# A change to a kernel

A Trainium2 kernel in Tile for eight cores. Each change is traced through the code before it is run; then its result is given, and at the end why.

## The inputs

From the reference program:

~~~python
D_MODEL = 1024
BATCH = 1
SEQ = 1024
DEPTH = 1
CHUNK = 64
Q_BLOCK = 128
PLE_DIM = 256
DEEPNORM_ALPHA = (2 * DEPTH) ** 0.25
DEEPNORM_BETA = (8 * DEPTH) ** -0.25
LN_EPS = 1e-5
RMS_EPS = 1e-6
MIX_WIDTH = D_MODEL
HEAD_DIM = 64
POOL_WIDTH = MIX_WIDTH // 4
POOL_GROUPS = 4
POOL_GROUP_DIM = POOL_WIDTH // POOL_GROUPS
POOL_WINDOWS = (2, 4, 8, 16)
SSD_WIDTH = 3 * MIX_WIDTH // 8
SSD_HEADS = SSD_WIDTH // HEAD_DIM
SSD_GROUPS = 2
SSD_STATE = 128
SSD_CONV = 4
SSD_XBC_WIDTH = SSD_WIDTH + 2 * SSD_GROUPS * SSD_STATE
SB_WIDTH = MIX_WIDTH - POOL_WIDTH - SSD_WIDTH
SB_HEADS = SB_WIDTH // HEAD_DIM
COL_POOL = 0
COL_Z = COL_POOL + POOL_WIDTH
COL_XBC = COL_Z + SSD_WIDTH
COL_DT = COL_XBC + SSD_XBC_WIDTH
COL_Q = COL_DT + SSD_HEADS
COL_K = COL_Q + SB_WIDTH
COL_V = COL_K + SB_WIDTH
IN_COLS = COL_V + SB_WIDTH
D_FF = ((8 * D_MODEL // 3 + 255) // 256) * 256
FFN_CONV = 3
kernel_name = 'hybrid_pool_ssd_stickbreak_deepnorm_trunk'
~~~

The reference program's inputs, by name, type and shape, before any split over the cores:

~~~text
x: bfloat16 [1, 1024, 1024]
p: bfloat16 [1, 1, 1024, 256]
w_in: bfloat16 [1, 1024, 2694]
pool_w: bfloat16 [1, 4, 64, 64]
pool_scale: bfloat16 [1, 256]
ssd_conv_w: bfloat16 [1, 4, 896]
ssd_conv_b: bfloat16 [1, 896]
ssd_dt_bias: bfloat16 [1, 6]
ssd_a_log: bfloat16 [1, 6]
ssd_d: bfloat16 [1, 6]
ssd_norm_w: bfloat16 [1, 384]
w_out: bfloat16 [1, 1024, 1024]
ln1_g: bfloat16 [1, 1024]
ln1_b: bfloat16 [1, 1024]
ffn_w_up: bfloat16 [1, 1024, 5632]
ffn_conv_w: bfloat16 [1, 3, 5632]
ffn_conv_b: bfloat16 [1, 5632]
ffn_w_down: bfloat16 [1, 2816, 1024]
ln2_g: bfloat16 [1, 1024]
ln2_b: bfloat16 [1, 1024]
ple_w_gate: bfloat16 [1, 1024, 1024]
ple_w_proj: bfloat16 [1, 256, 1024]
~~~

## The kernel

This version passes the check below. Parts that the changes do not touch are left out, as marked.

~~~python
from contextlib import ExitStack
import concourse.bass as bass
import concourse.tile as tile
from concourse import mybir
BF = mybir.dt.bfloat16
F32 = mybir.dt.float32
ACT = mybir.ActivationFunctionType
OP = mybir.AluOpType
GROUPS = [list(range(8))]
ALPHA = 2.0 ** 0.25
NEG = -1.0e30
DEP = mybir.DependencyInfo(mybir.DependencyClass.Sync, mybir.DependencyReason.DATA)
_DUMP = ()
def input_shard_spec():
    return {}
def kernel(tc, ins, outs):
    nc = tc.nc
    es = ExitStack()
    ds = bass.ds
    pid_s = nc.sync.partition_id()
    pid_v = nc.vector.partition_id()
    pid_a = nc.scalar.partition_id()
    cst = es.enter_context(tc.sbuf_pool(name="cst", bufs=1))
    wts = es.enter_context(tc.sbuf_pool(name="wts", bufs=1))
    dmp = [0]
    def dump(name, ap, parts=128):
        if name not in _DUMP:
            return
        n = 1
        for d in ap.shape[1:]:
            n *= d
        t = cst.tile([128, 1024], BF, name="dump")
        nc.vector.memset(t[:], 0.0)
        dst = t[0:parts, 0:n]
        names = "abcd"[: len(ap.shape) - 1]
        if len(names) > 1:
            kw = {c: ap.shape[i + 1] for i, c in enumerate(names)}
            dst = dst.rearrange("p (%s) -> p %s" % (" ".join(names), " ".join(names)), **kw)
        nc.vector.tensor_copy(dst, ap)
        nc.sync.dma_start(out=outs[0][0, dmp[0] * 128:(dmp[0] + 1) * 128, :], in_=t[:])
        dmp[0] += 1
    def exchange(out_ap, in_ap, repeat=None, rearrange=None, stream=None):
        with tc.collective(replica_groups=GROUPS, shared_outs=[out_ap], sems=1, stream=stream) as cc:
            inc = cc.remote_dma_broadcast_einops(
                out_ap, in_ap, remote_sem=cc.sems[0], repeat=repeat, rearrange=rearrange)
            cc.wait_inc(cc.sems[0], inc, acquire=[out_ap])
    def after(inst, *earlier):
        for e in earlier:
            tc.add_manual_dep(inst.ins, e.ins.name, DEP, reason="load order")
    pre = []
    def load(out, in_, *gates, depth=3):
        d = nc.sync.dma_start(out=out, in_=in_)
        after(d, *gates)
        if len(pre) >= depth:
            after(d, pre[-depth])
        pre.append(d)
        return d
    x = ins["x"][0]
    win = ins["w_in"][0].rearrange("(k p) c -> p k c", p=128)
    xkv = cst.tile([128, 1024], BF, name="xkv")
    xtok = cst.tile([128, 1024], BF, name="xtok")
    xhal = cst.tile([32, 1024], BF, name="xhal")
    ms = ExitStack()
    ET = mybir.EngineType
    ms.enter_context(tc.manual_schedule(engines={ET.PE, ET.Activation, ET.DVE, ET.Pool, ET.SP}))
    mx = ExitStack()
    mxp = mx.enter_context(tc.sbuf_pool(name="mxp", bufs=1))
    wi = ExitStack()
    wip = wi.enter_context(tc.sbuf_pool(name="wip", bufs=1, side="right"))
    wxa = wip.tile([128, 8, 512], BF, name="wxa")
    wxb = wip.tile([128, 8, 384], BF, name="wxb")
    wdt = wip.tile([128, 8, 6], BF, name="wdt")
    wk = wip.tile([128, 8, 384], BF, name="wk")
    wv = wip.tile([128, 8, 384], BF, name="wv")
    wq = wip.tile([128, 8, 384], BF, name="wq")
    wp = wip.tile([128, 8, 256], BF, name="wp")
    dg = wip.tile([128, 28, 128], BF, name="dg", tag="dgz")
    prmc = cst.tile([28, 128], BF, name="prmc")
    prm = cst.tile([21, 128], BF, name="prm")
    cbr = cst.tile([1, 896], BF, name="cbr")
    hp = cst.tile([128, 3, 6], BF, name="hp")
    pwb = cst.tile([128, 2, 128], BF, name="pwb")
    rows = lambda h: h[:].flatten().rearrange("(t p) -> t p", p=128)
    mhalf = cst.tile([128, 2], F32, name="mhalf")
    nc.vector.memset(mhalf[:], -0.5)
    warm = cst.tile([128, 2], F32, name="warm")
# ... lines 87 to 91 left out
    nc.scalar.dma_start(out=cbr[:], in_=ins["ssd_conv_b"][0:1, :])
    nc.sync.dma_start(out=wxa[:, 0:4, :], in_=win[:, 0:4, 640:1152])
    nc.sync.dma_start(out=xtok[0:64, :], in_=x[ds(pid_s * 64, 64), :])
    nc.sync.dma_start(out=xtok[64:128, :], in_=x[ds(pid_s * 64 + 512, 64), :])
    nc.sync.dma_start(out=xhal[0:16, :], in_=x[ds((pid_s * 64 + 1008) % 1024, 16), :])
    nc.sync.dma_start(out=xhal[16:32, :], in_=x[ds(pid_s * 64 + 496, 16), :])
    nc.sync.dma_start(out=wxa[:, 4:8, :], in_=win[:, 4:8, 640:1152])
    nc.sync.dma_start(out=wxb[:], in_=win[:, :, 1152:1536])
    nc.sync.dma_start(out=xkv[:], in_=x[ds(pid_s * 128, 128), :])
    nc.sync.dma_start(out=wk[:], in_=win[:, :, 1926:2310])
    nc.sync.dma_start(out=wv[:], in_=win[:, :, 2310:2694])
    nc.sync.dma_start(out=wq[:], in_=win[:, :, 1542:1926])
    nc.sync.dma_start(out=hp[:, 2, :], in_=ins["ssd_d"][0].partition_broadcast(128))
    nc.sync.dma_start(out=prm[0:2, :], in_=rows(ins["pool_scale"]))
    nc.sync.dma_start(out=prm[2:5, :], in_=rows(ins["ssd_norm_w"]))
    nc.sync.dma_start(out=prm[5:13, :], in_=rows(ins["ln1_g"]))
    nc.sync.dma_start(out=prm[13:21, :], in_=rows(ins["ln1_b"]))
    wrm = mxp.tile([128, 512], BF, name="wrm")
    nc.vector.memset(wrm[:], 0.0)
    ident = cst.tile([128, 128], BF, name="ident")
    nc.gpsimd.memset(ident[:], 1.0)
    nc.gpsimd.affine_select(out=ident[:], in_=ident[:], compare_op=OP.is_equal, fill=0.0,
                            base=0, pattern=[[-1, 128]], channel_multiplier=1)
    nones = cst.tile([128, 128], BF, name="nones")
    nc.vector.memset(nones[:], -1.0)
    ones = cst.tile([128, 128], F32, name="ones")
    nc.vector.memset(ones[:], 1.0)
    ahi = 1.1875
    al = cst.tile([128, 2, 128], BF, name="al")
    for i, v in enumerate((ahi, ALPHA - ahi)):
        nc.gpsimd.tensor_scalar(al[:, i, :], ident[:], v, None, OP.mult)
    hrow = cst.tile([1, 128], BF, name="hrow")
    nc.vector.memset(hrow[:], 0.5)
    blk = cst.tile([128, 2], F32, name="blk")
    nc.vector.memset(blk[:], 0.0)
    nc.vector.memset(blk[0:64, 0:1], 1.0)
    nc.vector.memset(blk[64:128, 1:2], 1.0)
    nzt = cst.tile([128, 8], F32, name="nzt")
    nc.vector.memset(nzt[:], 1.0)
    nc.vector.memset(nzt[:, 0:1], 0.0)
    nz = cst.tile([128, 1], F32, name="nz")
    nc.vector.tensor_copy(nz[:], nzt[:, ds(pid_v, 1)])
    iz = cst.tile([128, 1], F32, name="iz")
    nc.vector.tensor_scalar(iz[:], nz[:], -1.0, 1.0, OP.mult, OP.add)
    qz = mxp.tile([128, 3, 2, 128], BF, name="qz")
    nc.vector.memset(qz[0:64, :, 1, :], 0.0)
    nc.vector.memset(qz[64:128, :, 0, :], 0.0)
    hsend = mxp.tile([128, 8, 2, 48], BF, name="hsend")
    nc.vector.memset(hsend[:, 0, 0, :], 0.0)
    acc3 = mxp.tile([128, 768], BF, name="acc3")
    accv = acc3[:].rearrange("p (h c) -> p h c", c=128)
    nc.vector.memset(accv[:, :, 0:64], 0.0)
    m1 = cst.tile([128, 128], F32, name="m1")
    nc.gpsimd.affine_select(out=m1[:], in_=ones[:], compare_op=OP.is_gt, fill=0.0,
                            base=0, pattern=[[-1, 128]], channel_multiplier=1)
    nc.gpsimd.memset(m1[64:128, 0:64], 0.0)
    m2 = cst.tile([128, 128], F32, name="m2")
    nc.gpsimd.affine_select(out=m2[:], in_=ones[:], compare_op=OP.is_ge, fill=0.0,
                            base=0, pattern=[[1, 128]], channel_multiplier=-1)
    nc.gpsimd.memset(m2[0:64, 64:128], 0.0)
    ngm = cst.tile([128, 128], BF, name="ngm")
    nc.gpsimd.memset(ngm[:], 0.0)
    nc.gpsimd.affine_select(out=ngm[:], in_=ngm[:], compare_op=OP.is_ge, fill=NEG,
                            base=0, pattern=[[1, 128]], channel_multiplier=-1)
    nc.gpsimd.memset(ngm[0:64, 64:128], NEG)
    wtab = cst.tile([128, 896], BF, name="wtab")
    nc.gpsimd.memset(wtab[:], 0.0)
    nc.gpsimd.affine_select(out=wtab[:], in_=wtab[:], compare_op=OP.is_gt, fill=NEG,
                            base=-384, pattern=[[1, 896]], channel_multiplier=-1)
    ntri = cst.tile([128, 128], BF, name="ntri")
# ... lines 162 to 164 left out
    cnt = cst.tile([128, 2, 64], F32, name="cnt")
# ... lines 166 to 172 left out
    psu = pm.enter_context(tc.psum_pool(name="psu", bufs=2))
    psm = pm.enter_context(tc.psum_pool(name="psm", bufs=3))
    pso = pm.enter_context(tc.psum_pool(name="pso", bufs=1))
    def pt(shape, dt=F32, name="m"):
        return psm.tile(shape, dt, name=name, tag="m")
    def spin(n):
        w = psu.tile([128, 512], F32, name="spin", tag="u")
        for i in range(n):
            nc.tensor.matmul(w[:], lhsT=wrm[:, 0:128], rhs=wrm[:], start=True, stop=True)
# ... lines 182 to 185 left out
    pcc = cst.tile([128, 28], F32, name="pcc")
    nc.vector.tensor_copy(pcc[:], pcv[:])
    dg = wip.tile([128, 28, 128], BF, name="dg", tag="dgz")
# ... lines 189 to 195 left out
    xT = mxp.tile([128, 8, 2, 80], BF, name="xT")
# ... lines 197 to 202 left out
    xTm = mxp.tile([128, 8, 128], BF, name="xTm")
# ... lines 204 to 213 left out
    dtr = mxp.tile([128, 6], F32, name="dtr")
    nc.vector.tensor_add(dtr[:], pdt[:], hp[:, 0, :])
    dt = mxp.tile([128, 6], F32, name="dt")
    nc.scalar.activation(dt[:], dtr[:], ACT.Softplus)
    ea_log = mxp.tile([128, 6], F32, name="ea_log")
# ... lines 219 to 222 left out
    adt = mxp.tile([128, 6], F32, name="adt")
    nc.vector.scalar_tensor_tensor(adt[:], dt[:], -1.0, ea_log[:], OP.mult, OP.mult)
    adt2 = mxp.tile([128, 2, 6], F32, name="adt2")
    for b in range(2):
        nc.vector.tensor_scalar(adt2[:, b, :], adt[:], blk[:, b:b + 1], None, OP.mult)
    adtM = mxp.tile([128, 6, 128], F32, name="adtM", tag="adtM")
    nc.gpsimd.tensor_tensor(adtM[:], m2[:].unsqueeze(1).to_broadcast([128, 6, 128]),
                            adt[:].unsqueeze(2).to_broadcast([128, 6, 128]), OP.mult)
    inv = cst.tile([128, 2, 2, 64], F32, name="inv")
    for t in range(2):
        for hf in range(2):
            w = float((2, 4, 8, 16)[2 * t + hf])
            s = slice(64 * hf, 64 * hf + 64)
            nc.vector.tensor_scalar_min(cnt[s, t, :], cnt[s, t, :], w)
            nc.vector.memset(inv[s, t, :, :], 1.0 / w)
    icnt = cst.tile([128, 2, 64], F32, name="icnt")
    nc.vector.reciprocal(icnt[:], cnt[:])
    nc.vector.tensor_sub(icnt[:], icnt[:], inv[:, :, 0, :])
    nc.vector.scalar_tensor_tensor(inv[:, :, 0, :], icnt[:], iz[:], inv[:, :, 0, :], OP.mult, OP.add)
    u = mxp.tile([128, 7, 2, 67], BF, name="u")
    for t0, eng in ((0, nc.scalar.copy), (3, nc.vector.tensor_copy), (6, nc.scalar.copy)):
        nt = min(3, 7 - t0)
        pxb = pt([128, 3, 2, 67])
        for i in range(nt):
            t = t0 + i
            wx = wxa[:, :, t * 128:(t + 1) * 128] if t < 4 else wxb[:, :, t * 128 - 512:t * 128 - 384]
            for k in range(8):
                nc.tensor.matmul(pxb[:, i, :, :], lhsT=wx[:, k, :], rhs=xT[:, k, :, 13:80],
                                 start=k == 0, stop=k == 7)
        eng(u[:, t0:t0 + nt, :, :], pxb[:, 0:nt, :, :])
    xkT = mxp.tile([128, 8, 128], BF, name="xkT")
    pxk = [psu.tile([128, 4, 128], BF, name="pxk", tag="u") for i in range(2)]
    for k in range(8):
        nc.tensor.transpose(pxk[k // 4][:, k % 4, :], xkv[:, k * 128:(k + 1) * 128], ident[:])
    nc.vector.tensor_copy(xkT[:, 0:4, :], pxk[0][:])
    nc.scalar.copy(xkT[:, 4:8, :], pxk[1][:])
    th = mxp.tile([128, 7, 128], F32, name="th", tag="th")
    xa = mxp.tile([128, 7, 128], BF, name="xa")
    fl = lambda a: a.rearrange("p t c -> p (t c)")
    for t0, t1 in ((0, 4), (4, 7)):
        pc_ = psu.tile([128, 4, 128], F32, name="pconv", tag="u")
        for t in range(t0, t1):
            for j in range(4):
                nc.tensor.matmul(pc_[:, t - t0, :], lhsT=dg[:, j * 7 + t, :], rhs=u[:, t, :, j:j + 64],
                                 start=j == 0, stop=False)
            nc.tensor.matmul(pc_[:, t - t0, :], lhsT=cbr[0:1, t * 128:(t + 1) * 128], rhs=hrow[:], start=False, stop=True)
        nc.scalar.activation(th[:, t0:t1, :], pc_[:, 0:t1 - t0, :], ACT.Tanh)
        nc.vector.scalar_tensor_tensor(fl(xa[:, t0:t1, :]), fl(th[:, t0:t1, :]), 1.0, fl(pc_[:, 0:t1 - t0, :]),
                                       OP.add, OP.mult)
    dump("xa", xa[:])
    kvE = mxp.tile([128, 8, 768], BF, name="kvE")
    srecv = mxp.tile([128, 8, 108], F32, name="srecv")
    hprev = mxp.tile([128, 8, 2, 48], BF, name="hprev")
    ce = ExitStack()
    cc = ce.enter_context(tc.collective(replica_groups=GROUPS, shared_outs=[kvE[:], srecv[:], hprev[:]], sems=3))
    def send(i, out_ap, in_ap, **kw):
        inc = cc.remote_dma_broadcast_einops(out_ap, in_ap, remote_sem=cc.sems[i], **kw)
        cc.wait_inc(cc.sems[i], inc, acquire=[out_ap])
    pk = pt([128, 3, 128])
    for m in range(3):
        for k in range(8):
            nc.tensor.matmul(pk[:, m, :], lhsT=wk[:, k, m * 128:(m + 1) * 128], rhs=xkT[:, k, :],
                             start=k == 0, stop=k == 7)
    kvs = mxp.tile([128, 768], BF, name="kvs")
    ptr = pt([128, 5, 128], BF)
    for t in (3, 4, 0, 1, 2):
        nc.tensor.transpose(ptr[:, t, :], xa[:, t, :], ident[:])
    pdd = pt([128, 4, 6])
    nc.tensor.matmul(pdd[:, 0, :], lhsT=m1[:], rhs=adt[:], start=True, stop=True)
    nc.tensor.matmul(pdd[:, 1, :], lhsT=m2[:], rhs=adt[:], start=True, stop=True)
    nc.tensor.matmul(pdd[:, 2:4, :], lhsT=ones[:], rhs=adt2[:], start=True, stop=True)
    dec = mxp.tile([128, 4, 6], F32, name="dec")
    nc.scalar.activation(dec[:], pdd[:], ACT.Exp)
    tot = dec[:, 2:4, :]
    bch = lambda a: a.unsqueeze(2).to_broadcast([128, 6, 64])
    xst = mxp.tile([128, 6, 64], BF, name="xst")
    nc.vector.tensor_copy(xst[:].rearrange("p h c -> p (h c)"), ptr[:, 0:3, :].rearrange("p t c -> p (t c)"))
    btok = mxp.tile([128, 2, 128], BF, name="btok")
    nc.scalar.copy(btok[:], ptr[:, 3:5, :])
    nc.scalar.copy(kvs[:, 0:384].rearrange("p (m q) -> p m q", m=3), pk[:])
    xdt = mxp.tile([128, 6, 64], BF, name="xdt")
    nc.vector.tensor_tensor(xdt[:], xst[:], bch(dt[:]), OP.mult)
    xdd = mxp.tile([128, 6, 64], BF, name="xdd")
    nc.vector.tensor_tensor(xdd[:], xdt[:], bch(dec[:, 0, :]), OP.mult)
    pcb = pt([128, 2, 128])
    for g in range(2):
        nc.tensor.matmul(pcb[:, g, :], lhsT=xa[:, 3 + g, :], rhs=xa[:, 5 + g, :], start=True, stop=True)
    pv = pt([128, 384])
    for k in range(8):
        nc.tensor.matmul(pv[:], lhsT=xkT[:, k, :], rhs=wv[:, k, :], start=k == 0, stop=k == 7)
    kvd = nc.scalar.copy(kvs[:, 384:768], pv[:])
    ssend = mxp.tile([128, 8, 108], F32, name="ssend")
    nc.vector.tensor_copy(ssend[:, :, 96:108],
                          tot.rearrange("p b h -> p (b h)").unsqueeze(1).to_broadcast([128, 8, 12]))
    for b in range(2):
        pst = pt([128, 384])
        for g in range(2):
            nc.tensor.matmul(pst[:, g * 192:(g + 1) * 192], lhsT=btok[b * 64:b * 64 + 64, g, :],
                             rhs=xdd[b * 64:b * 64 + 64, 3 * g:3 * g + 3, :].rearrange("p h c -> p (h c)"),
                             start=True, stop=True)
        nc.vector.tensor_copy(
            ssend[:, :, b * 48:b * 48 + 48].rearrange("p s (h c) -> p s h c", h=6),
            pst[:].rearrange("p (h s c) -> p s h c", h=6, s=8))
    send(0, kvE[:], kvs[:], repeat="R p f -> S p R f")
    send(1, srecv[:], ssend[:], rearrange="R p S f -> S p R f")
    sst = cc.last_trigger
    cbs = mxp.tile([128, 2, 128], BF, name="cbs")
    nc.vector.tensor_copy(cbs[:], pcb[:])
    pq = pt([128, 3, 128])
    for m in range(3):
        for k in range(8):
            nc.tensor.matmul(pq[:, m, :], lhsT=wq[:, k, m * 128:(m + 1) * 128], rhs=xTm[:, k, :],
                             start=k == 0, stop=k == 7)
    nc.scalar.mul(qz[0:64, :, 0, :], pq[0:64, :, :], 0.125)
    nc.vector.tensor_scalar(qz[64:128, :, 1, :], pq[64:128, :, :], 0.125, None, OP.mult)
    wz = wip.tile([128, 8, 384], BF, name="wz", tag="dgz")
    load(wz[:, 0:4, :], win[:, 0:4, 256:640], sst)
# ... lines 340 to 342 left out
    wo = wts.tile([128, 8, 1024], BF, name="wo")
# ... lines 344 to 346 left out
    wpj = wts.tile([128, 2, 1024], BF, name="wpj")
    for k in range(2):
        load(wpj[:, k, :], ins["ple_w_proj"][0, k * 128:k * 128 + 128, :])
    ptok = cst.tile([128, 256], BF, name="ptok")
    load(ptok[0:64, :], ins["p"][0, 0][ds(pid_s * 64, 64), :])
    load(ptok[64:128, :], ins["p"][0, 0][ds(pid_s * 64 + 512, 64), :])
    wg = wts.tile([128, 8, 1024], BF, name="wg")
# ... lines 354 to 356 left out
    fprm = cst.tile([8, 352], BF, name="fprm")
# ... lines 358 to 363 left out
    wup = wts.tile([128, 8, 2, 352], BF, name="wup")
# ... lines 365 to 368 left out
    E6 = mxp.tile([128, 6, 128], BF, name="E6")
    G6 = mxp.tile([128, 6, 128], BF, name="G6")
# ... lines 371 to 376 left out
    cmask = cst.tile([128, 4, 64], BF, name="cmask")
# ... lines 378 to 382 left out
    xsD = mxp.tile([128, 6, 64], BF, name="xsD")
# ... lines 384 to 386 left out
    pc = cst.tile([128, 21], F32, name="pc")
    nc.vector.tensor_copy(pc[:], pprm[:])
    units = [(7, 6), (5, 4), (3,), (2,), (1,), (0,)]
    def scores(ps, u):
        if len(u) == 2:
            for s, kb in enumerate(u):
# ... lines 393 to 411 left out
    H = lambda L, s: L[:, s * 384:(s + 1) * 384]
# ... lines 413 to 415 left out
    zt = mxp.tile([128, 384], F32, name="zt")
    zg = mxp.tile([128, 384], F32, name="zg")
    u0 = mxp.tile([128, 2, 2, 80], F32, name="u0")
    gp = nc.gpsimd
    pz = pu = None
    for i, un in enumerate(units):
        ps = psu.tile([128, 768], F32, name="ps", tag="u")
        scores(ps, un)
        kept[i] = ps
        L = mxp.tile([128, 768], BF, name="L%d" % i)
        nc.scalar.activation(L[:], ps[:], ACT.Softplus)
        Ls.append(L)
        if i == 1:
            a5 = mxp.tile([128, 384], BF, name="a5")
            nc.vector.tensor_add(a5[:], H(Ls[0], 0), H(Ls[0], 1))
            a4 = mxp.tile([128, 384], BF, name="a4")
# ... lines 432 to 434 left out
            sdec = mxp.tile([128, 6, 8, 16], F32, name="sdec", tag="th")
            ssta = mxp.tile([128, 6, 8, 16], F32, name="ssta", tag="adtM")
            sout = mxp.tile([128, 6, 8, 16], F32, name="sout")
# ... lines 438 to 446 left out
        if 2 <= i < 5:
            nacc = mxp.tile([128, 768], BF, name="acc%d" % (4 - i))
# ... lines 449 to 472 left out
    po = pso.tile([128, 3, 128], F32, name="po")
    def seg(ps, a, b, lhsT, rhs_of):
        c = a
        while c < b:
            e = min(b, (c // 512 + 1) * 512)
            nc.tensor.matmul(ps[:, c:e], lhsT=lhsT, rhs=rhs_of(c, e), start=False, stop=True, skip_group_check=True)
            c = e
    def weights(i):
# ... lines 481 to 483 left out
        else:
            ps = psu.tile([128, 768], F32, name="ps", tag="u")
# ... lines 486 to 494 left out
        W = wpool.tile([128, 768], BF, name="W")
        nc.scalar.activation(W[:], ps[:], ACT.Exp)
        return W
    def values(i, W, first, last):
        un = units[i]
        for h in range(6):
            o = 64 * (h % 2)
            vl = lambda kb: kvE[:, kb, 384 + h * 64:384 + h * 64 + 64]
            def mm(c0, c1, kb, rhs):
                nc.tensor.matmul(po[o:o + 64, h // 2, c0:c1], lhsT=vl(kb), rhs=rhs,
                                 start=first and h < 2, stop=last, skip_group_check=True)
            if len(un) == 2:
                for s, kb in enumerate(un):
                    mm(64, 128, kb, W[:, s * 384 + h * 64:s * 384 + h * 64 + 64])
            else:
                mm(0, 128, un[0], W[:, h * 128:h * 128 + 128])
    mixT = cst.tile([128, 8, 128], BF, name="mixT")
    y1 = mxp.tile([128, 6, 64], F32, name="y1")
    hg = mxp.tile([128, 384], F32, name="hg")
    sq = mxp.tile([128, 384], F32, name="sq")
    ss = mxp.tile([128, 2], F32, name="ss")
    hgn = mxp.tile([128, 384], BF, name="hgn")
    s2 = mxp.tile([128, 2, 2, 80], F32, name="s2")
    s4 = mxp.tile([128, 2, 2, 80], F32, name="s4")
    s8 = mxp.tile([128, 2, 80], F32, name="s8")
    s16 = mxp.tile([128, 2, 80], F32, name="s16")
    pw = mxp.tile([128, 2, 2, 64], F32, name="pw")
    pd = mxp.tile([128, 2, 2, 64], BF, name="pd")
# ... lines 523 to 527 left out
    for t, hf, src in ((0, 0, s2[:, 0]), (0, 1, s4[:, 0]), (1, 0, s8[:]), (1, 1, s16[:])):
# ... lines 529 to 534 left out
    for n, i in enumerate(order):
        Wt[i] = weights(i)
        if n == 0:
            pyd = pt([128, 6, 64])
            for h in range(6):
                nc.tensor.matmul(pyd[:, h, :], lhsT=G6[:, h, :], rhs=xdt[:, h, :], start=h == 0, stop=False, skip_group_check=True)
            nc.tensor.matmul(pyd[:].rearrange("p h c -> p (h c)"), lhsT=ident[:], rhs=xsD[:].rearrange("p h c -> p (h c)"),
                             start=False, stop=True, skip_group_check=True)
        if n == 3:
            pyo = pt([128, 6, 64])
            hpv = hprev[:].rearrange("p r b (h c) -> p b h r c", h=6)
            for b in range(2):
                for h in range(6):
                    nc.tensor.matmul(pyo[b * 64:b * 64 + 64, h, :], lhsT=xa[:, 5 + h // 3, b * 64:b * 64 + 64],
                                     rhs=hpv[:, b, h, :, :], start=True, stop=True, skip_group_check=True)
            nc.vector.tensor_tensor(y1[:], pyo[:], bch(dec[:, 1, :]), OP.mult)
            nc.vector.tensor_tensor(y1[:], y1[:], pyd[:], OP.add)
            dump("y1", y1[:])
            nc.vector.scalar_tensor_tensor(hg[:], y1[:].rearrange("p h c -> p (h c)"), 0.5, zg[:], OP.mult, OP.mult)
            for g in range(2):
                nc.scalar.activation(sq[:, g * 192:(g + 1) * 192], hg[:, g * 192:(g + 1) * 192], ACT.Square,
                                     accum_out=ss[:, g:g + 1])
            nc.vector.tensor_scalar(ss[:], ss[:], 1.0 / 192.0, 1e-6, OP.mult, OP.add)
            gp.tensor_tensor(ss[:], ss[:], mhalf[:], OP.pow)
            for g in range(2):
                nc.vector.tensor_scalar(hgn[:, g * 192:(g + 1) * 192], hg[:, g * 192:(g + 1) * 192], ss[:, g:g + 1],
                                        None, OP.mult)
        if n == 4:
            pmx = pt([128, 2, 128])
            for t in range(2):
                nc.tensor.matmul(pmx[:, t, :], lhsT=pwb[:, t, :], rhs=pd[:, t, :, :].rearrange("p b c -> p (b c)"),
                                 start=True, stop=True)
                nc.vector.tensor_scalar(mixT[:, t, :], pmx[:, t, :], pc[:, t:t + 1], None, OP.mult)
        if n == 5:
            pth = pt([128, 3, 128], BF)
            for t in range(3):
                nc.tensor.transpose(pth[:, t, :], hgn[:, t * 128:(t + 1) * 128], ident[:])
                nc.vector.tensor_scalar(mixT[:, 2 + t, :], pth[:, t, :], pc[:, 2 + t:3 + t], None, OP.mult)
        if n >= 1:
            values(order[n - 1], Wt[order[n - 1]], n == 1, False)
    wi.close()
    ltp = es.enter_context(tc.sbuf_pool(name="ltp", bufs=1, side="right", reuse_waits="tile"))
    bc = ltp.tile([128, 4, 1024], BF, name="bc")
    for i, n in enumerate(("ln1_g", "ln1_b", "ln2_g", "ln2_b")):
        load(bc[:, i, :], ins[n][0].partition_broadcast(128))
    st = cst.tile([128, 2, 6], F32, name="st")
    pwo = [pt([128, 512]) for n in range(2)]
    for n in range(2):
        for i in range(2):
            nc.tensor.matmul(pwo[n][:], lhsT=al[:, i, :], rhs=xtok[:, n * 512:(n + 1) * 512], start=i == 0, stop=False)
    for k in range(5):
        for n in range(2):
            nc.tensor.matmul(pwo[n][:], lhsT=mixT[:, k, :], rhs=wo[:, k, n * 512:(n + 1) * 512], start=False, stop=False)
    values(3, Wt[3], False, True)
    nc.vector.tensor_copy(mixT[:, 5:7, :], po[:, 0:2, :])
    nc.scalar.copy(mixT[:, 7, :], po[:, 2, :])
    dump("mixT", mixT[:])
    for n in range(2):
        for k in range(5, 8):
            nc.tensor.matmul(pwo[n][:], lhsT=mixT[:, k, :], rhs=wo[:, k, n * 512:(n + 1) * 512], start=False, stop=k == 7)
        nc.vector.bn_stats(st[:, n, :], pwo[n][:])
    def ln_scale(st):
        mv = cst.tile([128, 2], F32, name="mv")
        nc.vector.bn_aggr(mv[:], st[:].rearrange("p a b -> p (a b)"))
        rs = cst.tile([128, 1], F32, name="rs")
        nc.vector.tensor_scalar(rs[:], mv[:, 1:2], 1e-5, None, OP.add)
        nc.gpsimd.tensor_tensor(rs[:], rs[:], mhalf[:, 0:1], OP.pow)
        return mv, rs
    pT = cst.tile([128, 2, 128], BF, name="pT")
    pp = pt([128, 2, 128], BF)
    for k in range(2):
        nc.tensor.transpose(pp[:, k, :], ptok[:, k * 128:(k + 1) * 128], ident[:])
    nc.scalar.copy(pT[:], pp[:])
    pj = cst.tile([128, 1024], BF, name="pj")
    ppj = psu.tile([128, 1024], F32, name="ppj", tag="u")
    for n in range(2):
        for k in range(2):
            nc.tensor.matmul(ppj[:, n * 512:(n + 1) * 512], lhsT=pT[:, k, :], rhs=wpj[:, k, n * 512:(n + 1) * 512],
                             start=k == 0, stop=k == 1)
    nc.scalar.copy(pj[:], ppj[:])
    mv, rs = ln_scale(st)
    xh = cst.tile([128, 1024], BF, name="xh")
    x1s = cst.tile([128, 8, 128], BF, name="x1s")
    nmr = cst.tile([128, 1], F32, name="nmr")
    nc.vector.tensor_scalar(xh[:, 0:512], pwo[0][:], mv[:, 0:1], rs[:], OP.subtract, OP.mult)
    nc.vector.scalar_tensor_tensor(nmr[:], mv[:, 0:1], -1.0, rs[:], OP.mult, OP.mult)
    nc.scalar.activation(xh[:, 512:1024], pwo[1][:], ACT.Identity, bias=nmr[:], scale=rs[:])
    for n in range(2):
        for hf in range(2):
            pxh = psu.tile([128, 2, 128], BF, name="pxh", tag="u")
            for i in range(2):
                k = 4 * n + 2 * hf + i
                nc.tensor.transpose(pxh[:, i, :], xh[:, k * 128:(k + 1) * 128], ident[:])
                o, src = x1s[:, k, :], pxh[:, i, :]
                if hf:
                    nc.vector.tensor_scalar(o, src, pc[:, 5 + k:6 + k], pc[:, 13 + k:14 + k], OP.mult, OP.add)
                else:
                    nc.scalar.activation(o, src, ACT.Identity, bias=pc[:, 13 + k:14 + k], scale=pc[:, 5 + k:6 + k])
    dump("x1s", x1s[:])
    ms.close()
    pm.close()
    mx.close()
    fx = es.enter_context(tc.sbuf_pool(name="fx", bufs=1))
    psf = es.enter_context(tc.psum_pool(name="psf", bufs=3))
    psd = es.enter_context(tc.psum_pool(name="psd", bufs=1))
    wdn = [ltp.tile([128, 8, 1024], BF, name="wdn%d" % t) for t in range(2)]
    dsrc = ins["ffn_w_down"][0].rearrange("(r q) c -> r q c", r=8)
    def load_dn(tl, t, *gate):
        n = 128 if t < 2 else 96
        for r in range(0, 8, 2):
            load(tl[0:n, r:r + 2, :], dsrc[r:r + 2, t * 128:t * 128 + n, :].rearrange("r q c -> q r c"),
                 *gate)
    wdn.append(fx.tile([128, 8, 1024], BF, name="wdn2"))
    p1 = psf.tile([128, 3, 8], BF, name="p1", tag="f")
    for t in range(3):
        n = 128 if t < 2 else 96
        nc.tensor.transpose(p1[0:n, t, :], fprm[:, t * 128:t * 128 + n], ident[0:8, 0:8])
    fc = cst.tile([128, 3, 8], F32, name="fc")
    nc.vector.tensor_copy(fc[:, 0:2, :], p1[:, 0:2, :])
    nc.vector.tensor_copy(fc[0:96, 2, :], p1[0:96, 2, :])
    x1E = fx.tile([128, 2, 8, 4, 128], BF, name="x1E", tag="big")
    for b in range(2):
        exchange(x1E[:, b].rearrange("p r k c -> p r (k c)"),
                 x1s[:, 4 * b:4 * b + 4, :].rearrange("p k c -> p (k c)"), repeat="R p f -> S p R f",
                 stream="x1%d" % b)
    x1T = lambda k: x1s[:, k, :]
    sg = fx.tile([128, 1024], F32, name="sg")
    pgt = psf.tile([128, 1024], F32, name="pf", tag="f")
    for n in range(2):
        for k in range(8):
            nc.tensor.matmul(pgt[:, n * 512:(n + 1) * 512], lhsT=x1T(k), rhs=wg[:, k, n * 512:(n + 1) * 512],
                             start=k == 0, stop=k == 7)
    nc.scalar.activation(sg[:], pgt[:], ACT.Tanh, scale=0.5)
    res = fx.tile([128, 1024], F32, name="res")
    nc.vector.scalar_tensor_tensor(res[:], sg[:], 1.0, pj[:], OP.add, OP.mult)
    x1t = fx.tile([128, 1024], F32, name="x1t")
    nc.gpsimd.tensor_tensor(x1t[:], xh[:], bc[:, 0, :], OP.mult)
    nc.gpsimd.tensor_tensor(x1t[:], x1t[:], bc[:, 1, :], OP.add)
    nc.gpsimd.tensor_scalar(x1t[:], x1t[:], ALPHA, None, OP.mult)
    nc.vector.scalar_tensor_tensor(res[:], res[:], 0.5, x1t[:], OP.mult, OP.add)
    cbuf = es.enter_context(tc.sbuf_pool(name="cbuf", bufs=2))
    ffr = []
    for t in range(3):
        n = 128 if t < 2 else 96
        cs = []
        for g in range(2):
            pf = psf.tile([128, 1024], F32, name="pf", tag="f")
            for b in range(2):
                for k in range(8):
                    mm = nc.tensor.matmul(pf[0:n, b * 512:(b + 1) * 512], lhsT=wup[:, k, g, t * 128:t * 128 + n],
                                          rhs=x1E[:, k // 4, :, k % 4, b * 64:(b + 1) * 64], start=k == 0, stop=k == 7)
                    if t == 0 and g == 0 and b == 0 and k == 7:
                        for i in range(3):
                            load_dn(wdn[i], i, mm)
            c = cbuf.tile([128, 1024], F32, name="c%d" % g)
            nc.scalar.activation(c[0:n, :], pf[0:n, :], ACT.Identity, bias=fc[0:n, t, 6 + g:7 + g],
                                 scale=fc[0:n, t, 4 + g:5 + g])
            nc.vector.scalar_tensor_tensor(c[0:n, 1:1024], pf[0:n, 0:1023], fc[0:n, t, 2 + g:3 + g], c[0:n, 1:1024],
                                           OP.mult, OP.add)
            nc.vector.scalar_tensor_tensor(c[0:n, 2:1024], pf[0:n, 0:1022], fc[0:n, t, g:g + 1], c[0:n, 2:1024],
                                           OP.mult, OP.add)
            cs.append(c)
        sl = cbuf.tile([128, 1024], F32, name="sl")
        nc.scalar.activation(sl[0:n, :], cs[0][0:n, :], ACT.Silu)
        asd = fx.tile([128, 8, 2, 64], BF, name="asd%d" % t)
# ... lines 700 to 702 left out
        fr = fx.tile([128, 8, 128], BF, name="ffr%d" % t)
        exchange(fr[0:n], asd[0:n].rearrange("p s b c -> p s (b c)"), rearrange="R p S f -> S p R f",
                 stream="a%d" % t)
        ffr.append(fr)
    pdn = psd.tile([128, 1024], F32, name="pdn")
    for t in range(3):
        n = 128 if t < 2 else 96
        for hf in range(2):
            for r in range(8):
                nc.tensor.matmul(pdn[:, hf * 512:(hf + 1) * 512], lhsT=ffr[t][0:n, r, :],
                                 rhs=wdn[t][0:n, r, hf * 512:(hf + 1) * 512],
                                 start=t == 0 and r == 0, stop=t == 2 and r == 7)
    st2 = cst.tile([128, 2, 6], F32, name="st2")
    for n in range(2):
        s = slice(n * 512, (n + 1) * 512)
        nc.vector.tensor_add(res[:, s], res[:, s], pdn[:, s])
        nc.vector.bn_stats(st2[:, n, :], res[:, s])
    mv, rs = ln_scale(st2)
    fin = fx.tile([128, 1024], BF, name="fin")
    xo = fx.tile([128, 1024], BF, name="xo")
    for n in range(2):
        s = slice(n * 512, (n + 1) * 512)
        nc.vector.tensor_scalar(xo[:, s], res[:, s], mv[:, 0:1], rs[:], OP.subtract, OP.mult)
        nc.vector.tensor_mul(fin[:, s], xo[:, s], bc[:, 2, s])
        nc.vector.tensor_add(fin[:, s], fin[:, s], bc[:, 3, s])
    finE = fx.tile([128, 2, 8, 512], BF, name="finE", tag="big")
    for n in range(2):
        exchange(finE[:, n], fin[:, n * 512:(n + 1) * 512], repeat="R p f -> S p R f", stream="o%d" % n)
        if not _DUMP:
            for b in range(2):
                nc.sync.dma_start(
                    out=outs[0][0, b * 512:(b + 1) * 512, n * 512:(n + 1) * 512].rearrange("(r i) c -> i r c", r=8),
                    in_=finE[b * 64:b * 64 + 64, n])
    es.close()
~~~

## The check

Each version is built for the chip and then run in the instruction-level simulator with its race detector on. The run must end, and the outputs must be finite and agree with the reference within bounds. A version can fail by a data race, a semaphore race, a deadlock, NaN or inf, wrong values, a read of memory that it has not written, or a refusal by the build. The simulator fills memory that was never written with NaN and refuses most reads of bytes that still belong to an earlier tile. Tile gives a tile its slot at its first write; tiles of one tag take their slots in the order in which the code first writes them, while other ready work may be reordered; a deadlock over slots is found when the kernel is built.

## Change 1, to the kernel above

~~~diff
--- before.py
+++ after.py
@@ -2,6 +2,7 @@
 import concourse.bass as bass
 import concourse.tile as tile
 from concourse import mybir
+from concourse.libnrt import CoreAddress, get_dma_mask_from_physical, logical_to_physical_core_id
 BF = mybir.dt.bfloat16
 F32 = mybir.dt.float32
 ACT = mybir.ActivationFunctionType
@@ -120,6 +121,8 @@
     al = cst.tile([128, 2, 128], BF, name="al")
     for i, v in enumerate((ahi, ALPHA - ahi)):
         nc.gpsimd.tensor_scalar(al[:, i, :], ident[:], v, None, OP.mult)
+    idh = cst.tile([128, 128], BF, name="idh")
+    nc.gpsimd.tensor_scalar(idh[:], ident[:], 0.5, None, OP.mult)
     hrow = cst.tile([1, 128], BF, name="hrow")
     nc.vector.memset(hrow[:], 0.5)
     blk = cst.tile([128, 2], F32, name="blk")
@@ -256,6 +259,21 @@
         nc.tensor.transpose(pxk[k // 4][:, k % 4, :], xkv[:, k * 128:(k + 1) * 128], ident[:])
     nc.vector.tensor_copy(xkT[:, 0:4, :], pxk[0][:])
     nc.scalar.copy(xkT[:, 4:8, :], pxk[1][:])
+    pk = pt([128, 3, 128])
+    for m in range(3):
+        for k in range(8):
+            nc.tensor.matmul(pk[:, m, :], lhsT=wk[:, k, m * 128:(m + 1) * 128], rhs=xkT[:, k, :],
+                             start=k == 0, stop=k == 7)
+    kvs = mxp.tile([128, 768], BF, name="kvs")
+    nc.vector.tensor_copy(kvs[:, 0:384].rearrange("p (m q) -> p m q", m=3), pk[:])
+    kvE = mxp.tile([128, 8, 768], BF, name="kvE")
+    srecv = mxp.tile([128, 8, 108], F32, name="srecv")
+    hprev = mxp.tile([128, 8, 2, 48], BF, name="hprev")
+    ce = ExitStack()
+    cc = ce.enter_context(tc.collective(replica_groups=GROUPS, shared_outs=[kvE[:], srecv[:], hprev[:]], sems=3))
+    def send(i, out_ap, in_ap, **kw):
+        inc = cc.remote_dma_broadcast_einops(out_ap, in_ap, remote_sem=cc.sems[i], **kw)
+        cc.wait_inc(cc.sems[i], inc, acquire=[out_ap])
     th = mxp.tile([128, 7, 128], F32, name="th", tag="th")
     xa = mxp.tile([128, 7, 128], BF, name="xa")
     fl = lambda a: a.rearrange("p t c -> p (t c)")
@@ -269,21 +287,13 @@
         nc.scalar.activation(th[:, t0:t1, :], pc_[:, 0:t1 - t0, :], ACT.Tanh)
         nc.vector.scalar_tensor_tensor(fl(xa[:, t0:t1, :]), fl(th[:, t0:t1, :]), 1.0, fl(pc_[:, 0:t1 - t0, :]),
                                        OP.add, OP.mult)
+        if t0 == 0:
+            pv = pt([128, 384])
+            for k in range(8):
+                nc.tensor.matmul(pv[:], lhsT=xkT[:, k, :], rhs=wv[:, k, :], start=k == 0, stop=k == 7)
+            kvd = nc.scalar.copy(kvs[:, 384:768], pv[:])
+            send(0, kvE[:], kvs[:], repeat="R p f -> S p R f")
     dump("xa", xa[:])
-    kvE = mxp.tile([128, 8, 768], BF, name="kvE")
-    srecv = mxp.tile([128, 8, 108], F32, name="srecv")
-    hprev = mxp.tile([128, 8, 2, 48], BF, name="hprev")
-    ce = ExitStack()
-    cc = ce.enter_context(tc.collective(replica_groups=GROUPS, shared_outs=[kvE[:], srecv[:], hprev[:]], sems=3))
-    def send(i, out_ap, in_ap, **kw):
-        inc = cc.remote_dma_broadcast_einops(out_ap, in_ap, remote_sem=cc.sems[i], **kw)
-        cc.wait_inc(cc.sems[i], inc, acquire=[out_ap])
-    pk = pt([128, 3, 128])
-    for m in range(3):
-        for k in range(8):
-            nc.tensor.matmul(pk[:, m, :], lhsT=wk[:, k, m * 128:(m + 1) * 128], rhs=xkT[:, k, :],
-                             start=k == 0, stop=k == 7)
-    kvs = mxp.tile([128, 768], BF, name="kvs")
     ptr = pt([128, 5, 128], BF)
     for t in (3, 4, 0, 1, 2):
         nc.tensor.transpose(ptr[:, t, :], xa[:, t, :], ident[:])
@@ -299,7 +309,6 @@
     nc.vector.tensor_copy(xst[:].rearrange("p h c -> p (h c)"), ptr[:, 0:3, :].rearrange("p t c -> p (t c)"))
     btok = mxp.tile([128, 2, 128], BF, name="btok")
     nc.scalar.copy(btok[:], ptr[:, 3:5, :])
-    nc.scalar.copy(kvs[:, 0:384].rearrange("p (m q) -> p m q", m=3), pk[:])
     xdt = mxp.tile([128, 6, 64], BF, name="xdt")
     nc.vector.tensor_tensor(xdt[:], xst[:], bch(dt[:]), OP.mult)
     xdd = mxp.tile([128, 6, 64], BF, name="xdd")
@@ -307,10 +316,6 @@
     pcb = pt([128, 2, 128])
     for g in range(2):
         nc.tensor.matmul(pcb[:, g, :], lhsT=xa[:, 3 + g, :], rhs=xa[:, 5 + g, :], start=True, stop=True)
-    pv = pt([128, 384])
-    for k in range(8):
-        nc.tensor.matmul(pv[:], lhsT=xkT[:, k, :], rhs=wv[:, k, :], start=k == 0, stop=k == 7)
-    kvd = nc.scalar.copy(kvs[:, 384:768], pv[:])
     ssend = mxp.tile([128, 8, 108], F32, name="ssend")
     nc.vector.tensor_copy(ssend[:, :, 96:108],
                           tot.rearrange("p b h -> p (b h)").unsqueeze(1).to_broadcast([128, 8, 12]))
@@ -323,7 +328,6 @@
         nc.vector.tensor_copy(
             ssend[:, :, b * 48:b * 48 + 48].rearrange("p s (h c) -> p s h c", h=6),
             pst[:].rearrange("p (h s c) -> p s h c", h=6, s=8))
-    send(0, kvE[:], kvs[:], repeat="R p f -> S p R f")
     send(1, srecv[:], ssend[:], rearrange="R p S f -> S p R f")
     sst = cc.last_trigger
     cbs = mxp.tile([128, 2, 128], BF, name="cbs")
@@ -564,18 +568,20 @@
             for t in range(2):
                 nc.tensor.matmul(pmx[:, t, :], lhsT=pwb[:, t, :], rhs=pd[:, t, :, :].rearrange("p b c -> p (b c)"),
                                  start=True, stop=True)
+            for t in range(2):
                 nc.vector.tensor_scalar(mixT[:, t, :], pmx[:, t, :], pc[:, t:t + 1], None, OP.mult)
         if n == 5:
             pth = pt([128, 3, 128], BF)
             for t in range(3):
                 nc.tensor.transpose(pth[:, t, :], hgn[:, t * 128:(t + 1) * 128], ident[:])
+            for t in range(3):
                 nc.vector.tensor_scalar(mixT[:, 2 + t, :], pth[:, t, :], pc[:, 2 + t:3 + t], None, OP.mult)
         if n >= 1:
             values(order[n - 1], Wt[order[n - 1]], n == 1, False)
     wi.close()
     ltp = es.enter_context(tc.sbuf_pool(name="ltp", bufs=1, side="right", reuse_waits="tile"))
-    bc = ltp.tile([128, 4, 1024], BF, name="bc")
-    for i, n in enumerate(("ln1_g", "ln1_b", "ln2_g", "ln2_b")):
+    bc = ltp.tile([128, 2, 1024], BF, name="bc")
+    for i, n in enumerate(("ln2_g", "ln2_b")):
         load(bc[:, i, :], ins[n][0].partition_broadcast(128))
     st = cst.tile([128, 2, 6], F32, name="st")
     pwo = [pt([128, 512]) for n in range(2)]
@@ -606,12 +612,12 @@
         nc.tensor.transpose(pp[:, k, :], ptok[:, k * 128:(k + 1) * 128], ident[:])
     nc.scalar.copy(pT[:], pp[:])
     pj = cst.tile([128, 1024], BF, name="pj")
-    ppj = psu.tile([128, 1024], F32, name="ppj", tag="u")
+    ppj = [pt([128, 512]) for n in range(2)]
     for n in range(2):
         for k in range(2):
-            nc.tensor.matmul(ppj[:, n * 512:(n + 1) * 512], lhsT=pT[:, k, :], rhs=wpj[:, k, n * 512:(n + 1) * 512],
+            nc.tensor.matmul(ppj[n][:], lhsT=pT[:, k, :], rhs=wpj[:, k, n * 512:(n + 1) * 512],
                              start=k == 0, stop=k == 1)
-    nc.scalar.copy(pj[:], ppj[:])
+    spin(6)
     mv, rs = ln_scale(st)
     xh = cst.tile([128, 1024], BF, name="xh")
     x1s = cst.tile([128, 8, 128], BF, name="x1s")
@@ -622,14 +628,17 @@
     for n in range(2):
         for hf in range(2):
             pxh = psu.tile([128, 2, 128], BF, name="pxh", tag="u")
-            for i in range(2):
-                k = 4 * n + 2 * hf + i
+            ks = [4 * n + 2 * hf + i for i in range(2)]
+            for i, k in enumerate(ks):
                 nc.tensor.transpose(pxh[:, i, :], xh[:, k * 128:(k + 1) * 128], ident[:])
+            for i, k in enumerate(ks):
                 o, src = x1s[:, k, :], pxh[:, i, :]
                 if hf:
+                    nc.scalar.activation(o, src, ACT.Identity, bias=pc[:, 13 + k:14 + k], scale=pc[:, 5 + k:6 + k])
+                else:
                     nc.vector.tensor_scalar(o, src, pc[:, 5 + k:6 + k], pc[:, 13 + k:14 + k], OP.mult, OP.add)
-                else:
-                    nc.scalar.activation(o, src, ACT.Identity, bias=pc[:, 13 + k:14 + k], scale=pc[:, 5 + k:6 + k])
+    for n in range(2):
+        nc.scalar.copy(pj[:, n * 512:(n + 1) * 512], ppj[n][:])
     dump("x1s", x1s[:])
     ms.close()
     pm.close()
@@ -664,14 +673,14 @@
         for k in range(8):
             nc.tensor.matmul(pgt[:, n * 512:(n + 1) * 512], lhsT=x1T(k), rhs=wg[:, k, n * 512:(n + 1) * 512],
                              start=k == 0, stop=k == 7)
+    pdn = psd.tile([128, 1024], F32, name="pdn")
+    for k in range(8):
+        for i in range(2):
+            nc.tensor.matmul(pdn[:, k * 128:(k + 1) * 128], lhsT=x1T(k), rhs=al[:, i, :],
+                             start=k % 4 == 0 and i == 0, stop=False, skip_group_check=True)
     nc.scalar.activation(sg[:], pgt[:], ACT.Tanh, scale=0.5)
-    res = fx.tile([128, 1024], F32, name="res")
-    nc.vector.scalar_tensor_tensor(res[:], sg[:], 1.0, pj[:], OP.add, OP.mult)
-    x1t = fx.tile([128, 1024], F32, name="x1t")
-    nc.gpsimd.tensor_tensor(x1t[:], xh[:], bc[:, 0, :], OP.mult)
-    nc.gpsimd.tensor_tensor(x1t[:], x1t[:], bc[:, 1, :], OP.add)
-    nc.gpsimd.tensor_scalar(x1t[:], x1t[:], ALPHA, None, OP.mult)
-    nc.vector.scalar_tensor_tensor(res[:], res[:], 0.5, x1t[:], OP.mult, OP.add)
+    ple = fx.tile([128, 1024], BF, name="ple")
+    nc.vector.scalar_tensor_tensor(ple[:], sg[:], 1.0, pj[:], OP.add, OP.mult)
     cbuf = es.enter_context(tc.sbuf_pool(name="cbuf", bufs=2))
     ffr = []
     for t in range(3):
@@ -704,33 +713,52 @@
         exchange(fr[0:n], asd[0:n].rearrange("p s b c -> p s (b c)"), rearrange="R p S f -> S p R f",
                  stream="a%d" % t)
         ffr.append(fr)
-    pdn = psd.tile([128, 1024], F32, name="pdn")
+    for n in range(2):
+        nc.tensor.matmul(pdn[:, n * 512:(n + 1) * 512], lhsT=idh[:], rhs=ple[:, n * 512:(n + 1) * 512],
+                         start=False, stop=False, skip_group_check=True)
     for t in range(3):
         n = 128 if t < 2 else 96
         for hf in range(2):
             for r in range(8):
                 nc.tensor.matmul(pdn[:, hf * 512:(hf + 1) * 512], lhsT=ffr[t][0:n, r, :],
                                  rhs=wdn[t][0:n, r, hf * 512:(hf + 1) * 512],
-                                 start=t == 0 and r == 0, stop=t == 2 and r == 7)
+                                 start=False, stop=t == 2 and r == 7, skip_group_check=True)
     st2 = cst.tile([128, 2, 6], F32, name="st2")
     for n in range(2):
+        nc.vector.bn_stats(st2[:, n, :], pdn[:, n * 512:(n + 1) * 512])
+    mv, rs = ln_scale(st2)
+    fin = [fx.tile([128, 512], BF, name="fin%d" % n) for n in range(2)]
+    xo = [fx.tile([128, 512], BF, name="xo%d" % n) for n in range(2)]
+    nc.vector.tensor_scalar(xo[0][:], pdn[:, 0:512], mv[:, 0:1], rs[:], OP.subtract, OP.mult)
+    for n in range(2):
         s = slice(n * 512, (n + 1) * 512)
-        nc.vector.tensor_add(res[:, s], res[:, s], pdn[:, s])
-        nc.vector.bn_stats(st2[:, n, :], res[:, s])
-    mv, rs = ln_scale(st2)
-    fin = fx.tile([128, 1024], BF, name="fin")
-    xo = fx.tile([128, 1024], BF, name="xo")
-    for n in range(2):
-        s = slice(n * 512, (n + 1) * 512)
-        nc.vector.tensor_scalar(xo[:, s], res[:, s], mv[:, 0:1], rs[:], OP.subtract, OP.mult)
-        nc.vector.tensor_mul(fin[:, s], xo[:, s], bc[:, 2, s])
-        nc.vector.tensor_add(fin[:, s], fin[:, s], bc[:, 3, s])
-    finE = fx.tile([128, 2, 8, 512], BF, name="finE", tag="big")
-    for n in range(2):
-        exchange(finE[:, n], fin[:, n * 512:(n + 1) * 512], repeat="R p f -> S p R f", stream="o%d" % n)
-        if not _DUMP:
-            for b in range(2):
-                nc.sync.dma_start(
-                    out=outs[0][0, b * 512:(b + 1) * 512, n * 512:(n + 1) * 512].rearrange("(r i) c -> i r c", r=8),
-                    in_=finE[b * 64:b * 64 + 64, n])
+        if n:
+            nc.vector.tensor_scalar(xo[1][:], pdn[:, s], mv[:, 0:1], rs[:], OP.subtract, OP.mult)
+        nc.vector.tensor_mul(fin[n][:], xo[n][:], bc[:, 0, s])
+        nc.vector.tensor_add(fin[n][:], fin[n][:], bc[:, 1, s])
+    finE = [fx.tile([128, 8, 512], BF, name="finE%d" % n) for n in range(2)]
+    def store(n, r, src):
+        for b in range(2):
+            dst = outs[0][0, b * 512:(b + 1) * 512, n * 512:(n + 1) * 512].rearrange("(r i) c -> i r c", r=8)
+            nc.sync.dma_start(out=dst[:, r, :], in_=src[b * 64:b * 64 + 64])
+    masks = {}
+    with tc.collective(replica_groups=GROUPS, shared_outs=[f[:] for f in finE], sems=2, stream="out") as cc:
+        for arm in tc.SwitchCoreId([mybir.EngineType.Pool, mybir.EngineType.SP], n=128):
+            rank = arm.logical % 8
+            base = arm.logical - rank
+            root = logical_to_physical_core_id(base, arm.node_id_4)
+            to = CoreAddress.from_physical(root)
+            mask = lambda c: get_dma_mask_from_physical(logical_to_physical_core_id(c, arm.node_id_4), root)
+            if rank:
+                for n in range(2):
+                    cc.remote_dma(finE[n][:, rank, :], fin[n][:], remote_sem=cc.sems[n], pid=to.pnc,
+                                  routing_id=to.rid, dma_engine_mask=mask(arm.logical))
+            else:
+                cc.wait_entry_barrier(synchronizes=[f[:] for f in finE])
+                total = sum(bin(mask(base + r)).count("1") for r in range(1, 8))
+                for n in range(2):
+                    cc.wait_inc(cc.sems[n], total, acquire=[finE[n][:]])
+                for n in range(2):
+                    store(n, 0, fin[n][:])
+                    store(n, slice(1, 8), finE[n][:, 1:8, :])
     es.close()
~~~

### Trace

1. Hunks in order.
 - Import of `CoreAddress` and the two core-id helpers.
 - New constant `idh` in `cst` (256 bytes per partition).
 - `pk`, `kvs`, `kvE`, `srecv`, `hprev`, the three-semaphore collective and `send` move ahead of the conv loop. `pv` and `send(0)` move inside its `t0 == 0` trip (tag "m").
 - The `pmx`, `pth` and `pxh` loops are split into all PE writes, then all reads. ACT and DVE swap roles in `pxh`.
 - `bc` shrinks from 4 rows to 2.
 - `ppj` becomes two one-bank "m" tiles, `spin(6)` takes a "u" tile, and the `pj` copies move last.
 - `pdn` is written early with `x1T(k)` times `al`. `ple` replaces `res` and `x1t`. The FFN matmuls lose their start.
 - The final layer norm reads PSUM. `fin`, `xo` and `finE` become pairs, and `finE` leaves tag "big".
 - A gather to rank 0 with two semaphores replaces the broadcast, and only rank 0 stores.

2. `idh`: `nc.gpsimd.tensor_scalar(idh[:], ident[:], 0.5, ...)` is SBUF to SBUF on Pool, after the `affine_select` that forms `ident`. All 128×128 elements are written before any read.

3. Tag "m", 3 slots, around the moved block. First writes now run pxb0, pxb1, pxb2, pk, pv, ptr, pdd, pcb, pst0, pst1, pq.
 - pk needs pxb0 gone; its reader is the first `eng(u...)`, already issued.
 - pv needs pxb1 gone and ptr needs pxb2 gone, both by copies into `u`.
 - pdd needs pk gone, by the DVE copy into `kvs[:, 0:384]`; that copy waits only on PE work already in front.
 - pcb needs pv gone, by `kvd` on ACT, which follows only Tanh of the first pconv.
 - pst0 can take ptr's slot (xst and btok copies), and pst1 can take pdd's (Exp).
 - pq takes pst0's after its DVE copy into `ssend`. pcb may stay live meanwhile.
 No cycle.

4. Does `send(0)` leave with complete data? `kvs[:, 0:384]` comes from DVE and `kvs[:, 384:768]` from `kvd`. Both are written before `send(0, kvE[:], kvs[:], ...)`, and Tile tracks both as sources. Semaphores 0 and 1 stay distinct, and the sequence is still send 0, then send 1. `sst = cc.last_trigger` still follows send 1. Every core reaches send 0 without needing received data, so an in-order wait after it can be met.

5. The split loops. In `pmx`, transposes or matmuls of all t precede reads of the same tile. The values and indices `pc[:, 5 + k:6 + k]` and `pc[:, 13 + k:14 + k]` are unchanged. For n=0, hf=0, `ks` is [0, 1]; for n=1, hf=1 it is [6, 7]. All 8 blocks of `x1s` are covered.

6. `ppj` slots. At this point `pwo[0]` and `pwo[1]` hold two slots and `pp` the third.
 - ppj[0] takes pp's slot after the ACT copy into `pT`.
 - ppj[1] finds pwo[0], pwo[1] and ppj[0] live. Its first write stands in the code before the last read of `pwo[0]`. Can that close a cycle? The read is `nc.vector.tensor_scalar(xh[:, 0:512], pwo[0][:], mv..., rs...)`. In front of it on DVE are bn_stats, bn_aggr and the 1e-5 add, with the Pool pow between.
 - None of those depends on ppj[1] or on the spin. PE stalls while DVE advances, and pwo[0] is freed.
 - ACT's next work is `xh[:, 512:1024]` from pwo[1], which is also independent. The ACT copies of ppj come after the pxh activations, which wait on PE transposes behind ppj[1]; PE is already free by then.
 A PE stall, not a cycle.

7. `spin(6)` writes its own "u" tile of one bank from `wrm`, set by a memset. No reader follows, and the pool stays open. The earlier "u" tiles hold scores consumed before `values(3, ...)`. The psu slot width remains two banks because of `ps` [128, 768] float32. Banks are 4 + 3 + 1 = 8.

8. `pdn`: psf 3×2 banks plus psd 2 banks is 8.
 - First trip k=0, i=0: start true, clears bank 0's bits and writes columns 0:128. At i=1 it adds.
 - k=1, i=0: start false with bits clear, so it overwrites; i=1 adds. k=3 does the same.
 - k=4, i=0: start true on the second bank. k=7 ends at column 1024.
 The Trainium skill's page "PSUM — Partial Sum Buffer" states exactly this: first_mm clears the bank's bits, and later matmuls overwrite where clear and add where set.
 Could another PE instruction on the same bank pass the start? The ordering rule for two TensorE instructions on a bank is queue order, kept by bank tracking, and all are full-row matmuls.
 Value: `x1s[:, k, :]` is feature by token, so the product is token by feature, scaled by 1.1875 plus (ALPHA − 1.1875). That equals the old `x1t`, rounded to bfloat16 once, with ln1 gain and bias already inside.

9. `ple` is (tanh + 1)·pj, and `idh` supplies the 0.5. All bits in both banks are set, so the `start=False` idh matmuls add. The FFN matmuls, all `start=False`, add as well. No other start touches pdn. The sum equals `res + pdn` of before.

10. Final norm: `bn_stats(st2[:, n, :], pdn[...])` has one PSUM input per instruction. `tensor_scalar` reads PSUM and writes bfloat16 SBUF with two float32 pointers. Readers follow the last writes of their bank. `bc[:, 0, s]` and `bc[:, 1, s]` are now ln2_g and ln2_b, matching the two loads.

11. SBUF in the last phase, in bytes per partition.
 - wts: 16384+4096+16384+11264 = 48128.
 - ltp: 4096+32768 = 36864.
 - fx: wdn2 16384, x1E 16384, sg 4096, ple 2048, asd 6144, ffr 6144, fin 2048, xo 2048, finE 16384, total 71680.
 - cbuf: 2×12288 = 24576.
 - cst, printed tiles: 27320.
 The sum is 208568 against about 212,800, so about 4.1 KiB remain before small-tile padding. Growth over the old version is 16384+2048+256−8192−4096 = 6400. Padding of the few tiny tiles is some hundred bytes. The pool behind `wpool` is declared in left-out lines. It fits on the printed lines, narrowly.

12. The gather. Rank r = 1..7 sends `fin[n]` to `finE[n][:, rank, :]` at the root with `cc.sems[n]`. The root waits for `total`, the sum of mask bits for r = 1 to 7.
 - Is each n separate? Yes: one semaphore per n, and each sender raises each once per masked engine, so the full sum implies all seven landed. The Trainium skill's page "DMA: Bandwidth & Descriptors" warns of shared semaphores with partial counts. Here the wait is for the whole total, with nothing later on that semaphore.
 - Does a write reach finE too early? Both finE tiles are listed in `shared_outs`, and the root does `cc.wait_entry_barrier(synchronizes=...)`, since it sends nothing itself. Neither shares a tag with x1E any longer.

13. Stores: `store(n, 0, fin[n][:])` gives [64, 512] to [64, 512]. `slice(1, 8)` gives [64, 7, 512] from `finE[n][:, 1:8, :]`, the parts that were received. Slot 0 of finE is never written and never read. Row b·512 + r·64 + i matches the token layout. Ranks 1 to 7 leave their own `outs` unwritten. Whether the check reads only core 0 is not shown; the explicit rank arm suggests so.

14. Weighing. No certain fault was found. The riskiest new access is the root's read of `finE[n][:, 1:8, :]`, closed by `cc.wait_inc(cc.sems[n], total, acquire=[finE[n][:]])`. Remaining risks are the narrow SBUF space, the builder's handling of the ppj[1] slot, and outputs stored on one core only. The forecast is a pass.

Verdict before the run: it passes the check (chance of passing: 66 in 100).

### Result

The version passed the check.

## Why change 1 passed

A near version deadlocked:

~~~text
concourse.bass_interp.DeadlockException: Deadlock detected!
Tile finE0_1328 (needed by I-1331, InstRemoteDMABroadcastHostgenTriggerAnt from kernel.py::745) is waiting for a slot of tag 'fin0' of pool 'fx' (bufs=1); all of that tag's slots are held by fin0_1318.
Tile finE1_1329 (needed by I-1331, InstRemoteDMABroadcastHostgenTriggerAnt from kernel.py::745) is waiting for a slot of tag 'fin1' of pool 'fx' (bufs=1); all of that tag's slots are held by fin1_1319.
If the tiles on a line above must be live at the same time, raise bufs= for their tag or give some of them another tag.
[cut]
~~~

From that version to this one:

~~~diff
--- before.py
+++ after.py
@@ -737,5 +737,5 @@
         nc.vector.tensor_mul(fin[n][:], xo[n][:], bc[:, 0, s])
         nc.vector.tensor_add(fin[n][:], fin[n][:], bc[:, 1, s])
-    finE = [fx.tile([128, 8, 512], BF, name="finE%d" % n, tag="fin%d" % n) for n in range(2)]
+    finE = [fx.tile([128, 8, 512], BF, name="finE%d" % n) for n in range(2)]
     def store(n, r, src):
         for b in range(2):
@@ -755,4 +755,5 @@
                                   routing_id=to.rid, dma_engine_mask=mask(arm.logical))
             else:
+                cc.wait_entry_barrier(synchronizes=[f[:] for f in finE])
                 total = sum(bin(mask(base + r)).count("1") for r in range(1, 8))
                 for n in range(2):
~~~

The tightest place is the last gather. `cc.remote_dma(finE[n][:, rank, :], fin[n][:], ...)` reads `fin[n]` and writes `finE[n]`, which the collective already needs at its opening line through `shared_outs` (line 745 of the near version, the line in the message), and the root still reads `fin[n]` in `store(n, 0, fin[n][:])`. Source and destination must therefore be live together. `fx` has `bufs=1`, and `name="finE%d" % n` without a tag gives each destination its own slot.

The near version had `tag="fin%d" % n`. Its message says that I-1331, a remote DMA trigger, waits for finE0_1328 and finE1_1329, whose only slots are held by fin0_1318 and fin1_1319. Those slots cannot be released before the sends that need the new tiles: a cycle found while building. The message names the waiting tiles and the holding tiles; that the sends and the root's store still read `fin[n]` after that point comes from the code.

The separate slots also fit. The printed tiles add up to 208568 of about 212,800 bytes, and the build accepted the kernel.

The same edit added `cc.wait_entry_barrier(synchronizes=...)` in the root's arm, which sends nothing. No run with separate slots but without the barrier is shown, and the near message concerns only slots, so nothing here shows what the barrier prevents. The root's stores from `finE[n]` (not the one from `fin[n]`) are held by `cc.wait_inc(cc.sems[n], total, acquire=[finE[n][:]])`: the wait executes nothing itself, but later reads of `finE[n]` wait for the count.

On a chip. No chip run of this version is shown, and a pass in the simulator leaves that open.

The trace in hindsight. Steps 11 and 12 decided it: the space sum (208568, leaving about 4,200 bytes) recounts exactly, and the barrier and full total are the right closings. The trace checked that `finE` is free of x1E's tag. It never asked whether `finE` can share with its own source `fin`, the near version's fault, so that risk was closed only by luck of the printed tags.

Step 8 is false in "all are full-row matmuls": at t == 2 the contraction covers 96 rows, in 16 matmuls (2 halves by 8 r).

Step 12's "once per masked engine" was a guess that fits `total`. The result settles the doubts over space, the `ppj[1]` slot and rank 0 alone storing, for this check. Step 11 set aside `wpool`, declared in left-out lines.

To carry over. When a collective's destination gets a tag or loses one, check that it does not share a `bufs=1` slot with the source of the same send or with any tile read after it. Then check that the extra slots fit and that a receiver which sends nothing has an entry barrier.
